# A change to a kernel

A Trainium2 kernel in Tile for eight cores. Each change is traced through the code before it is run; then its result is given, and at the end why.

## The inputs

From the reference program:

~~~python
D_MODEL = 1024
BATCH = 1
SEQ = 512
DEPTH = 2
N_MIXERS = 2
N_SSD_LAYERS = (DEPTH + 1) // 2
N_DSA_LAYERS = DEPTH // 2
EPS = 1e-6
SSD_EXPAND = 2
SSD_D_INNER = SSD_EXPAND * D_MODEL
SSD_HEAD_DIM = 64
SSD_HEADS = SSD_D_INNER // SSD_HEAD_DIM
SSD_GROUPS = 8
SSD_HEADS_PER_GROUP = SSD_HEADS // SSD_GROUPS
SSD_STATE = 128
SSD_CONV = 4
SSD_CHUNK = 128
SSD_GN = SSD_GROUPS * SSD_STATE
SSD_CONV_DIM = SSD_D_INNER + 2 * SSD_GN
SSD_PROJ = SSD_D_INNER + SSD_CONV_DIM + SSD_HEADS
ATT_HEADS = 16
ATT_KV_HEADS = 4
ATT_Q_PER_KV = ATT_HEADS // ATT_KV_HEADS
ATT_HEAD_DIM = 64
IDX_HEADS = 8
IDX_HEAD_DIM = 64
TOPK_MAX = 256
Q_BLOCK = 128
DSA_Q_END = ATT_HEADS * ATT_HEAD_DIM
DSA_K_END = DSA_Q_END + ATT_KV_HEADS * ATT_HEAD_DIM
DSA_V_END = DSA_K_END + ATT_KV_HEADS * ATT_HEAD_DIM
DSA_QI_END = DSA_V_END + IDX_HEADS * IDX_HEAD_DIM
DSA_KI_END = DSA_QI_END + IDX_HEAD_DIM
DSA_PROJ = DSA_KI_END + IDX_HEADS
MOE_GROUPS = 4
MOE_EXPERTS_PER_GROUP = 4
MOE_TOPK = 2
~~~

The reference program's inputs, by name, type and shape, before any split over the cores:

~~~text
x: bfloat16 [1, 512, 1024]
c: bfloat16 [1, 1024]
ada_w: bfloat16 [2, 1024, 6144]
ada_b: bfloat16 [2, 6144]
norm_mix: bfloat16 [2, 1024]
norm_ffn: bfloat16 [2, 1024]
ssd_w_in: bfloat16 [1, 1024, 6176]
ssd_conv_w: bfloat16 [1, 4, 4096]
ssd_conv_b: bfloat16 [1, 4096]
ssd_dt_bias: bfloat16 [1, 32]
ssd_a_log: bfloat16 [1, 32]
ssd_d: bfloat16 [1, 32]
ssd_norm: bfloat16 [1, 2048]
ssd_w_out: bfloat16 [1, 2048, 1024]
dsa_w_in: bfloat16 [1, 1024, 2120]
dsa_q_norm: bfloat16 [1, 64]
dsa_k_norm: bfloat16 [1, 64]
dsa_w_out: bfloat16 [1, 1024, 1024]
moe_w_group: bfloat16 [2, 1024, 4]
moe_b_group: bfloat16 [2, 4]
moe_w_expert: bfloat16 [2, 1024, 16]
moe_b_expert: bfloat16 [2, 16]
moe_w1: bfloat16 [2, 16, 1024, 256]
moe_w3: bfloat16 [2, 16, 1024, 256]
moe_w2: bfloat16 [2, 16, 256, 1024]
~~~

## The kernel

This version passes the check below. Parts that the changes do not touch are left out, as marked.

~~~python
import concourse.bass as bass
from concourse import mybir
from concourse.masks import make_identity
F32 = mybir.dt.float32
BF = mybir.dt.bfloat16
F16 = mybir.dt.float16
I32 = mybir.dt.int32
AF = mybir.ActivationFunctionType
ALU = mybir.AluOpType
AX = mybir.AxisListType
G8 = [list(range(8))]
EPS = 1e-6
NEG = -1e30
def input_shard_spec():
    e8 = ("core_a", "core_b", "hbm")
    return {
        "ada_w": (None, None, e8),
        "ada_b": (None, e8),
        "moe_w1": (None, e8, None, None),
        "moe_w3": (None, e8, None, None),
        "moe_w2": (None, e8, None, None),
    }
def kernel(tc, ins, outs):
    nc = tc.nc
    V, S, PE, GP, SY = nc.vector, nc.scalar, nc.tensor, nc.gpsimd, nc.sync
    out = outs[0]
    pid = nc.partition_id()
    def mm(o, l, r, start, stop):
        PE.matmul(o, l, r, start=start, stop=stop)
    def bc(cc, d, s, p, q):
        kind, p = p
        return cc.remote_dma_broadcast_einops(d, s, remote_sem=cc.sems[q], sizes={"a": 16} if "(c a)" in p else None, **{kind: p})
    def gather(dst, src, pat):
        with tc.collective(replica_groups=G8, shared_outs=[d for d in dst], sems=1) as cc:
            tot = 0
            for d, s, p in zip(dst, src, pat):
                tot += bc(cc, d, s, p, 0)
            cc.wait_inc(cc.sems[0], tot, acquire=[d for d in dst])
    from contextlib import ExitStack
    with ExitStack() as es:
        cst = es.enter_context(tc.sbuf_pool(name="cst", bufs=1))
        ps = es.enter_context(tc.psum_pool(name="ps", bufs=8))
        def bank(shape, dt=F32):
            return ps.tile(shape, dt, name="bank", tag="bank")
        identf = cst.tile([128, 128], F32, name="identf")
        make_identity(nc, identf[:])
        identb = cst.tile([128, 128], BF, name="identb")
        V.tensor_copy(identb[:], identf[:])
        ones = cst.tile([128, 128], F32, name="ones")
        V.memset(ones[:], 1.0)
        blk = cst.tile([128, 128], F32, name="blk")
# ... lines 52 to 54 left out
        one2 = cst.tile([1, 2], BF, name="one2")
        V.memset(one2[:], 0.0)
        V.memset(one2[:, 0:1], 1.0)
        onek = cst.tile([1, 128], BF, name="onek")
        V.memset(onek[:], 1.0)
        oner = cst.tile([1, 64], BF, name="oner")
        V.memset(oner[:], 1.0)
        sel = cst.tile([4, 512], F32, name="sel")
        GP.memset(sel[:], 1.0)
        GP.affine_select(out=sel[:], in_=sel[:], pattern=[[1, 512]], compare_op=ALU.is_ge, fill=0.0, base=0, channel_multiplier=-128)
        GP.affine_select(out=sel[:], in_=sel[:], pattern=[[-1, 512]], compare_op=ALU.is_ge, fill=0.0, base=127, channel_multiplier=128)
        maskn = cst.tile([128, 4, 128], BF, name="maskn")
        GP.memset(maskn[:], 0.0)
        GP.affine_select(out=maskn[:], in_=maskn[:], pattern=[[0, 4], [1, 128]], compare_op=ALU.is_ge, fill=NEG, base=0, channel_multiplier=-1)
        dsel = cst.tile([128, 128], F32, name="dsel")
        V.tensor_add(dsel[:, 0:64], identf[:, 0:64], identf[:, 64:128])
        V.tensor_copy(dsel[:, 64:128], dsel[:, 0:64])
        maskb = cst.tile([128, 512], F32, name="maskb")
        x0T = cst.tile([128, 8, 64], F32, name="x0T")
        x1T = cst.tile([128, 8, 64], F32, name="x1T")
        modA = [cst.tile([128, 8, 6], F32, name=f"modA{i}") for i in range(2)]
        vT = cst.tile([128, 40], F32, name="vT")
        aM = [cst.tile([128, 8], F32, name=f"aM{i}") for i in range(4)]
        wr = [cst.tile([128, 8, 20], BF, name=f"wr{i}") for i in range(2)]
        br = [cst.tile([1, 20], BF, name=f"br{i}") for i in range(2)]
        qn = cst.tile([128, 2], F32, name="qn")
        wp = es.enter_context(tc.sbuf_pool(name="wp", bufs=1))
        w1 = wp.tile([128, 2, 8, 256], BF, name="w1")
        w3 = wp.tile([128, 2, 8, 256], BF, name="w3")
        w2 = wp.tile([128, 2, 2, 1024], BF, name="w2")
        def load_moe(i, eng):
            for e in range(2):
                eng.dma_start(out=w1[:, e], in_=ins["moe_w1"][i, e].rearrange("(k p) f -> p k f", p=128))
                eng.dma_start(out=w3[:, e], in_=ins["moe_w3"][i, e].rearrange("(k p) f -> p k f", p=128))
            for e in range(2):
                eng.dma_start(out=w2[:, e], in_=ins["moe_w2"][i, e].rearrange("(f p) d -> p f d", p=128))
        def mod(i, j):
            return modA[i][:].rearrange("p r j -> p (r j)")[:, 8 * j:8 * j + 8]
        def rsqrt(y, v, tmp):
            V.tensor_scalar(y.bitcast(I32), v.bitcast(I32), -0.5, 1595932665.0, ALU.mult, ALU.add)
            for a, b in ((-0.703952253, 0.703952253 * 2.38924456), (-0.5, 1.5)):
                V.tensor_mul(tmp, y, y)
                V.scalar_tensor_tensor(tmp, tmp, a, v, ALU.mult, ALU.mult)
                V.scalar_tensor_tensor(y, tmp, b, y, ALU.add, ALU.mult)
        pAg = tc.sbuf_pool(name="pA", bufs=1)
        pA = pAg.__enter__()
        t = lambda shape, dt, name, **k: pA.tile(shape, dt, name=name, **k)
        vrow = t([40, 128], BF, "vrow")
        SY.dma_start(out=vrow[0:8, :], in_=ins["c"][0].rearrange("(k p) -> k p", p=128))
        x_sb = t([128, 4, 1024], BF, "x_sb", tag="xsb")
# ... lines 105 to 109 left out
        def load_ada(i):
            for h in range(2):
                SY.dma_start(out=adaw[i][:, 4 * h:4 * h + 4], in_=ins["ada_w"][i].rearrange("(k p) n -> p k n", p=128)[:, 4 * h:4 * h + 4])
# ... lines 113 to 129 left out
        for tt, (base, w) in enumerate([(0, 256), (128, 256), (2048, 128), (3072, 128)]):
# ... lines 131 to 150 left out
        def warm(n, l, r):
            p = bank([128, 512])
            for _ in range(n):
                mm(p[0:l.shape[1], :], l, r, True, True)
        tp = bank([128, 512], BF)
        PE.transpose(tp[:, 0:8], vrow[0:8, :], identb[0:8, 0:8])
        cond = t([128, 8], F32, "cond")
        S.activation(cond[:], tp[:, 0:8], AF.Silu)
        chl = t([128, 8, 2], BF, "chl")
        V.tensor_copy(chl[:, :, 0], cond[:])
        V.tensor_sub(chl[:, :, 1], cond[:], chl[:, :, 0])
        def ada(i):
            p = bank([128, 6, 2, 2])
            for h in range(2):
                for j in range(6):
                    for k in range(4 * h, 4 * h + 4):
                        mm(p[:, j, h, :], adaw[i][:, k, 128 * j:128 * j + 128], chl[:, k, :], k % 4 == 0, h == 0 and k == 3)
                    if h == 1:
                        mm(p[:, j, h, :], adab[:, i, 128 * j:128 * j + 128], one2[:], False, True)
            m = cst.tile([128, 6], F32, name=f"mloc{i}")
            V.tensor_reduce(m[:], p[:].rearrange("p j h q -> p j (h q)"), axis=AX.X, op=ALU.add)
            gather([modA[i][:]], [m[:]], [("repeat", "R p f -> S p R f")])
            V.scalar_tensor_tensor(aM[2 * i][:], mod(i, 1), 1.0, vT[:, 8 + 8 * i:16 + 8 * i], ALU.add, ALU.mult)
            V.scalar_tensor_tensor(aM[2 * i + 1][:], mod(i, 4), 1.0, vT[:, 24 + 8 * i:32 + 8 * i], ALU.add, ALU.mult)
        tp = bank([128, 512], BF)
        PE.transpose(tp[:, 0:40], vrow[:], identb[0:40, 0:40])
        V.tensor_copy(vT[:], tp[:, 0:40])
        ada(0)
        ss = t([128, 4], F32, "ss")
        junks = t([128, 2, 1024], BF, "junks", tag="Xd")
        for c in range(4):
            junk = junks[:, c % 2]
            if c % 2:
                V.tensor_tensor_reduce(junk, x_sb[:, c, :], x_sb[:, c, :], 1.0, 0.0, ALU.mult, ALU.add, ss[:, c:c + 1])
            else:
                S.activation(junk, x_sb[:, c, :], AF.Square, accum_out=ss[:, c:c + 1])
        V.tensor_scalar(ss[:], ss[:], 1.0 / 1024, EPS, ALU.mult, ALU.add)
        rs = t([128, 4], F32, "rs")
        rtmp = t([128, 4], F32, "rtmp")
        def bcast_rstd(ss, rs):
            rsqrt(rs[:], ss[:], rtmp[:])
            rbp = bank([128, 512])
            for c in range(4):
                dg = t([128, 128], F32, "dg", bufs=4)
                V.tensor_scalar(dg[:], identf[:], rs[:, c:c + 1], None, ALU.mult)
                mm(rbp[:, 128 * c:128 * c + 128], ones[:], dg[:], True, True)
            return rbp
        def xtr(k):
            tp = bank([128, 512], BF)
            for c in range(4):
                PE.transpose(tp[:, 128 * c:128 * c + 128], x_sb[:, c, 128 * k:128 * k + 128], identb[:])
            return tp
        tps = [xtr(k) for k in range(4)]
        rbp = bcast_rstd(ss, rs)
        rb = t([128, 512], F32, "rb")
        V.tensor_copy(rb[:], rbp[:])
        warm(3, identf[:], rb[:])
        hh = t([128, 8, 2, 512], BF, "hh")
        xr = [t([128, 4, 512], F32, f"xr{q}", tag=f"xr{q}") for q in range(2)]
        for k in range(4):
            V.tensor_mul(xr[0][:, k, :], tps[k][:], rb[:])
        for k in range(4, 8):
            V.tensor_mul(xr[1][:, k - 4, :], xtr(k)[:], rb[:])
        for k in range(8):
            h32 = t([128, 512], F32, "h32", bufs=3)
            S.activation(h32[:], xr[k // 4][:, k % 4, :], AF.Identity, bias=mod(0, 0)[:, k:k + 1], scale=aM[0][:, k:k + 1])
            V.tensor_copy(hh[:, k, 0, :], h32[:])
            (GP if k % 2 else V).tensor_sub(hh[:, k, 1, :], h32[:], hh[:, k, 0, :])
        def projs(cols):
            out = [bank([128, 512]) for _ in cols]
            for k in range(8):
                for p, (c0, w) in zip(out, cols):
                    for q in range(2):
                        mm(p[0:w, :], wi[:, k, c0:c0 + w], hh[:, k, q, :], k == 0 and q == 0, k == 7 and q == 1)
            return out
        pdt, pB_, pC_ = projs([(768, 4), (512, 128), (640, 128)])
        tp = bank([128, 512], BF)
        PE.transpose(tp[:, 0:20], crow[:], identb[0:20, 0:20])
        cT = t([128, 20], F32, "cT")
        V.tensor_copy(cT[:], tp[:, 0:20])
# ... lines 231 to 238 left out
        dskip = t([128, 4], F32, "dskip")
# ... lines 240 to 248 left out
        Acs = t([4, 512], F32, "Acs")
        for c in range(4):
            V.tensor_tensor_scan(Acs[:, 128 * c:128 * c + 128], ones[0:4, :], dA[:, 128 * c:128 * c + 128], 0.0, ALU.mult, ALU.add)
        def conv(tt, p, dst):
            u = t([128, 515], F32, "u", bufs=2)
            V.memset(u[:, 0:3], 0.0)
            S.copy(u[:, 3:515], p[:])
            acc = t([128, 512], F32, "acc", bufs=2)
            V.tensor_scalar(acc[:], u[:, 0:512], cT[:, 4 * tt:4 * tt + 1], cT[:, 16 + tt:17 + tt], ALU.mult, ALU.add)
            for j in range(1, 4):
                V.scalar_tensor_tensor(acc[:], u[:, j:j + 512], cT[:, 4 * tt + j:4 * tt + j + 1], acc[:], ALU.mult, ALU.add)
            S.activation(dst, acc[:], AF.Silu)
        BT = t([128, 512], F32, "BT")
        CT = t([128, 512], F32, "CT")
        xs = t([128, 2, 512], F32, "xs")
        conv(2, pB_, BT[:])
        conv(3, pC_, CT[:])
        px = projs([(256, 128)]) + projs([(384, 128)])
        conv(0, px[0], xs[:, 0, :])
        conv(1, px[1], xs[:, 1, :])
        tcp = bank([128, 2, 4, 4])
        for c in range(4):
            PE.transpose(tcp[:, 0, c, :], dtT[:, 128 * c:128 * c + 128], identf[0:4, 0:4])
            PE.transpose(tcp[:, 1, c, :], Acs[:, 128 * c:128 * c + 128], identf[0:4, 0:4])
        cols = t([128, 2, 4, 4], F32, "cols")
        V.tensor_copy(cols[:], tcp[:])
        ncol = t([128, 4, 4], F32, "ncol")
        V.tensor_scalar(ncol[:], tcp[:, 1], -1.0, None, ALU.mult)
        Dm = t([128, 4, 4, 128], F32, "Dm", tag="xr1")
        ce = t([128, 3, 4, 4], F32, "ce")
        for j in range(4):
            p = bank([128, 512])
            mm(p[:], sel[:, 128 * j:128 * j + 128], Acs[:], True, False)
            mm(p[:], identb[:], maskn[:].rearrange("p c l -> p (c l)"), False, True)
            V.tensor_copy(ce[:, 0, :, j], p[:].rearrange("p (c l) -> p c l", c=4)[:, :, 127])
            for c in range(4):
                S.activation(Dm[:, c, j, :], p[:, 128 * c:128 * c + 128], AF.Exp, bias=ncol[:, c, j:j + 1])
        V.tensor_add(ce[:, 1], ce[:, 0], ncol[:])
        V.tensor_copy(ce[:, 2], cols[:, 1])
        S.activation(ce[:], ce[:], AF.Exp)
        chd, decE, eA = ce[:, 0], ce[:, 1], ce[:, 2]
        szt = t([128, 4, 256], F32, "szt")
        def zproj(cp):
            p = bank([128, 2, 256])
            for cc_ in range(2):
                c = 2 * cp + cc_
                for k in range(8):
                    for q in range(2):
                        mm(p[:, cc_, :], hh[:, k, q, 128 * c:128 * c + 128], wi[:, k, 0:256], k == 0 and q == 0, k == 7 and q == 1)
            S.activation(szt[:, 2 * cp:2 * cp + 2, :], p[:], AF.Silu)
        zproj(0)
        cb = bank([128, 4, 128])
        for c in range(4):
            mm(cb[:, c, :], BT[:, 128 * c:128 * c + 128], CT[:, 128 * c:128 * c + 128], True, True)
        for c in range(4):
            V.tensor_mul(Dm[:, c], Dm[:, c], cb[:, c, :].unsqueeze(1).to_broadcast([128, 4, 128]))
        bp = bank([128, 4, 128])
        for c in range(4):
            PE.transpose(bp[:, c, :], BT[:, 128 * c:128 * c + 128], identf[:])
        Bt = t([128, 4, 128], F32, "Bt")
        S.copy(Bt[:], bp[:])
        Xd = t([128, 4, 4, 64], F32, "Xd", tag="Xd")
        Xe = t([128, 4, 4, 64], F32, "Xe", tag="Xe")
        XD = t([128, 4, 4, 64], F32, "XD", tag="xr0")
        for cp in range(2):
            xp = bank([128, 2, 4, 64])
            for cc_ in range(2):
# ... lines 316 to 321 left out
            for c in (2 * cp, 2 * cp + 1):
                if c < 3:
                    GP.tensor_mul(Xe[:, c], Xd[:, c], decE[:, c, :].unsqueeze(2).to_broadcast([128, 4, 64]))
        for c in range(4):
            GP.tensor_mul(XD[:, c], XD[:, c], dskip[:].unsqueeze(2).to_broadcast([128, 4, 64]))
        prev = t([128, 4, 4, 64], F32, "prev", tag="prev")
        for c in range(3):
            sp = bank([128, 256])
# ... lines 330 to 333 left out
            else:
                V.tensor_mul(prev[:, c + 1], prev[:, c], chd[:, c, :].unsqueeze(2).to_broadcast([128, 4, 64]))
                V.tensor_add(prev[:, c + 1], prev[:, c + 1], spv)
        zproj(1)
        tp = bank([128, 512], BF)
        for k in range(8):
            PE.transpose(tp[:, 64 * k:64 * k + 64], xo[:, 128 * k:128 * k + 128], identb[0:64, 0:64])
        S.copy(x0T[:].rearrange("p k t -> p (k t)"), tp[:])
        y2 = t([128, 4, 256], F32, "y2", tag="xsb")
        sqj = t([128, 256], F32, "sqj")
        for c in range(4):
            yb = bank([128, 2, 256])
            for j in range(4):
                mm(yb[:, 0, 64 * j:64 * j + 64], Dm[:, c, j, :], Xd[:, c, j, :], True, True)
            if c:
                mm(yb[:, 1, :], CT[:, 128 * c:128 * c + 128], prev[:, c].rearrange("p j d -> p (j d)"), True, True)
                V.tensor_mul(y2[:, c].rearrange("p (j d) -> p j d", j=4), yb[:, 1, :].rearrange("p (j d) -> p j d", j=4), eA[:, c, :].unsqueeze(2).to_broadcast([128, 4, 64]))
                V.tensor_add(XD[:, c].rearrange("p j d -> p (j d)"), XD[:, c].rearrange("p j d -> p (j d)"), y2[:, c])
            V.tensor_add(y2[:, c], yb[:, 0, :], XD[:, c].rearrange("p j d -> p (j d)"))
            V.tensor_mul(y2[:, c], y2[:, c], szt[:, c])
            S.activation(sqj[:], y2[:, c], AF.Square, accum_out=ss[:, c:c + 1])
        V.tensor_scalar(ss[:], ss[:], 1.0 / 256, EPS, ALU.mult, ALU.add)
        rsqrt(rs[:], ss[:], rtmp[:])
        yT = [bank([128, 512]) for _ in range(2)]
        for c in range(4):
            V.scalar_tensor_tensor(y2[:, c], y2[:, c], rs[:, c:c + 1], nwb[:], ALU.mult, ALU.mult)
# ... lines 360 to 369 left out
        pc = cst.tile([128, 1], I32, name="pc")
        GP.iota(pc[:], pattern=[[0, 1]], base=0, channel_multiplier=1)
        io = t([128, 1024], I32, "io", tag="prev")[:, 0:624]
        GP.iota(io, pattern=[[1, 624]], base=-112, channel_multiplier=0)
# ... lines 374 to 383 left out
        V.tensor_scalar(iof[:, 0:624], iof[:, 0:624], pf[:, 2:3], NEG, ALU.is_gt, ALU.mult)
        V.tensor_copy(maskb[:], iof[:, bass.ds(112 - pid * 16, 512)])
        gather([yrecv[:].rearrange("p r t h i -> p r (t h i)")], [ysend[:].rearrange("p s t h i -> p s (t h i)")], [("rearrange", "R p S f -> S p R f")])
        ada(1)
        hsq = cst.tile([128, 8, 64], F32, name="hsq")
        hxa = cst.tile([128, 8, 64], F32, name="hxa")
        hsp = cst.tile([128, 4, 64], F32, name="hsp")
        def stat(x, a, pc, p):
            s = slice(2 * pc, 2 * pc + 2)
            S.activation(hsq[:, s], x[:, s], AF.Square)
            GP.tensor_mul(hxa[:, s], x[:, s], a[:, s].unsqueeze(2).to_broadcast([128, 2, 64]))
            V.tensor_add(hsp[:, pc], hsq[:, 2 * pc], hsq[:, 2 * pc + 1])
            mm(p[:], ones[:], hsp[:, pc], pc == 0, pc == 3)
# ... lines 397 to 410 left out
        t2 = lambda shape, dt, name, **k: pB.tile(shape, dt, name=name, **k)
        wd = t2([128, 8, 2120], BF, "wd")
        wo = t2([128, 8, 1024], BF, "wo")
        def gate(dst, src):
            V.tensor_copy(dst, src)
        def load_dsa(src):
            gate(wd[0:1, :, 0], src[0:1, 0:8])
            gate(wo[0:1, :, 0], src[0:1, 0:8])
            for q in range(4):
                SY.dma_start(out=wd[:, 2 * q:2 * q + 2], in_=ins["dsa_w_in"][0].rearrange("(k p) n -> p k n", p=128)[:, 2 * q:2 * q + 2])
            for b in range(2):
                SY.dma_start(out=wo[:, 4 * b:4 * b + 4], in_=ins["dsa_w_out"][0].rearrange("(k p) n -> p k n", p=128)[:, 4 * b:4 * b + 4])
        def make_h(p, sh, hl):
            v = t2([128, 64], F32, "hv")
            r = t2([128, 64], F32, "hr")
            tm = t2([128, 64], F32, "htm")
            V.tensor_scalar(v[:], p[:], 1.0 / 1024, EPS, ALU.mult, ALU.add)
            rsqrt(r[:], v[:], tm[:])
            for f in range(2):
                s = slice(4 * f, 4 * f + 4)
                V.tensor_mul(hsq[:, s], hxa[:, s], r[:].unsqueeze(1).to_broadcast([128, 4, 64]))
            for f in range(2):
                s = slice(4 * f, 4 * f + 4)
                V.tensor_add(hsq[:, s], hsq[:, s], sh[:, s].unsqueeze(2).to_broadcast([128, 4, 64]))
                S.copy(hl[:, 0, s, :], hsq[:, s])
            for f in range(2):
                s = slice(4 * f, 4 * f + 4)
                V.tensor_sub(hl[:, 1, s, :], hsq[:, s], hl[:, 0, s, :])
        def moe(i, hst):
            hl = t2([128, 2, 8, 64], F16, "hl", bufs=2)
            make_h(hst, mod(i, 3), hl)
            hall = t2([128, 2, 8, 4, 64], F16, "hall")
            with tc.collective(replica_groups=G8, shared_outs=[hall[:, 0], hall[:, 1]], sems=2) as cc:
                inc = [bc(cc, hall[:, f].rearrange("p r k t -> p r (k t)"), hl[:, 0, 4 * f:4 * f + 4, :].rearrange("p k t -> p (k t)"), ("repeat", "R p f -> S p R f"), f) for f in range(2)]
                for f in range(2):
                    cc.wait_inc(cc.sems[f], inc[f], acquire=[hall[:, f]])
            rp = bank([64, 20])
            for k in range(8):
                for q in range(2):
# ... lines 450 to 471 left out
            S.activation(cm2[:], el[:].rearrange("p g e -> p (g e)"), AF.Exp, bias=nv)
            V.tensor_scalar(cm[:], el[:].rearrange("p g e -> p (g e)"), mxs[:, 1:2], gs, ALU.is_ge, ALU.mult)
            V.tensor_mul(cm[:], cm[:], cm2[:])
            ctp = bank([16, 64])
            PE.transpose(ctp[:], cm[:], identf[0:64, 0:64])
            cs = t2([16, 64], F32, "cs")
            V.tensor_copy(cs[:], ctp[:])
            cr = t2([2, 8, 64], F32, "cr")
            gather([cr[:]], [cs[:]], [("rearrange", "R (S e) t -> S e R t")])
            if i == 0:
                load_dsa(cr[:, 0, :])
            hid = t2([128, 2, 2, 512], F16, "hid")
            cb = []
            for e in range(2):
                for f in range(2):
                    pp = []
                    for w in (w1, w3):
                        p = bank([128, 512])
                        for k in range(8):
                            mm(p[:], w[:, e, k, 128 * f:128 * f + 128], hall[:, k // 4, :, k % 4, :], k == 0, k == 7)
                        pp.append(p)
                    s = t2([128, 512], F32, "s", tag="s", bufs=4)
                    S.activation(s[:], pp[0][:], AF.Silu)
                    if not cb:
                        for ee in range(2):
                            cbp = bank([128, 512])
                            mm(cbp[:], sel[0:2, 128 * ee:128 * ee + 128], cr[:].rearrange("e r t -> e (r t)"), True, True)
                            c_ = t2([128, 512], F32, f"cb{ee}")
                            S.copy(c_[:], cbp[:])
                            cb.append(c_)
                    GP.tensor_mul(s[:], s[:], cb[e][:])
                    V.tensor_mul(hid[:, e, f, :], s[:], pp[1][:])
            return hid
        def moe_out(i, hid, odt, sink):
            osend = [t2([128, 8, 2, 64], odt, f"osend{q}") for q in range(4)]
            orecv = [t2([128, 8, 2, 64], odt, f"orecv{q}") for q in range(4)]
            with tc.collective(replica_groups=G8, shared_outs=[o[:] for o in orecv], sems=4) as cc:
                inc = []
                for pc in range(4):
                    for dd in range(2):
                        d = 2 * pc + dd
                        p = bank([128, 512])
                        n = 0
                        for e in range(2):
                            for f in range(2):
                                mm(p[:], w2[:, e, f, 128 * d:128 * d + 128], hid[:, e, f, :], n == 0, n == 3)
                                n += 1
                        o, pv = osend[pc][:, :, dd, :], p[:].rearrange("p (r t) -> p r t", r=8)
                        if d % 2:
                            S.activation(o, pv, AF.Copy, scale=mod(i, 5)[:, d:d + 1])
                        else:
                            V.tensor_scalar(o, pv, mod(i, 5)[:, d:d + 1], None, ALU.mult)
                    inc.append(bc(cc, orecv[pc][:].rearrange("p r d t -> p r (d t)"), osend[pc][:].rearrange("p s d t -> p s (d t)"), ("rearrange", "R p S f -> S p R f"), pc))
                for pc in range(4):
                    cc.wait_inc(cc.sems[pc], inc[pc], acquire=[orecv[pc][:]])
            for pc in range(4):
                sink(pc, orecv[pc])
        hid = moe(0, hst)
        hst = bank([128, 64])
        def sink0(pc, o):
            osum = t2([128, 2, 64], F32, "osum", bufs=2)
            V.tensor_reduce(osum[:], o[:].rearrange("p r d t -> p d t r"), axis=AX.X, op=ALU.add)
            V.tensor_add(x0T[:, 2 * pc:2 * pc + 2], osum[:], x1T[:, 2 * pc:2 * pc + 2])
            stat(x0T, aM[2], pc, hst)
        moe_out(0, hid, F32, sink0)
        hl = t2([128, 2, 8, 64], F16, "hl", bufs=2)
        make_h(hst, mod(1, 0), hl)
        def pj(o, cols_ap):
            for k in range(8):
                for q in range(2):
                    mm(o, cols_ap(k), hl[:, q, k, :], k == 0 and q == 0, k == 7 and q == 1)
# ... lines 543 to 584 left out
            for q in range(2):
                mm(vp[:], hl[:, q, k, :], wd[:, k, 1280:1536], k == 0 and q == 0, k == 7 and q == 1)
        qsq = t2([128, 10, 64], F32, "qsq")
        kv_ = t2([128, 2, 64], F32, "kv_")
        kr = t2([128, 2, 64], F32, "kr")
        ktm = t2([128, 2, 64], F32, "ktm")
        S.activation(qsq[:, 8:10, :], kp[:], AF.Square)
        kss = bank([128, 2, 64])
        mm(kss[:], blk[:], qsq[:, 8:10, :], True, True)
        vs = t2([64, 256], BF, "vs")
        S.copy(vs[:], vp[:])
        V.tensor_scalar(kv_[:], kss[:], 1.0 / 64, EPS, ALU.mult, ALU.add)
        rsqrt(kr[:], kv_[:], ktm[:])
        kpk16 = t2([128, 2, 2, 64], F16, "kpk16")
        for b in range(2):
            h = slice(64 * b, 64 * b + 64)
# ... lines 601 to 612 left out
        qss = bank([128, 8])
        for kv in range(4):
            mm(qss[:, 2 * kv:2 * kv + 2], qsq[:, 2 * kv:2 * kv + 2, :].rearrange("p u t -> p (u t)"), blk[:, 0:128:64], True, True)
        rq = t2([128, 3, 8], F32, "rq")
        scf = t2([128, 512], F32, "scf")
        V.tensor_add(scf[:], scp[:], maskb[:])
        tk = t2([128, 256], F32, "tk")
        V.tensor_copy(tk[0:64, :], scf[0:64, 0:256])
        V.tensor_copy(tk[64:128, :], scf[64:128, 256:512])
        V.tensor_scalar(rq[:, 1], qss[:], 1.0 / 64, EPS, ALU.mult, ALU.add)
        rsqrt(rq[:, 0], rq[:, 1], rq[:, 2])
        sall = t2([128, 8, 512], F32, "sall", tag="sall")
        k16 = kall[:]
        for kv in range(4):
# ... lines 627 to 635 left out
        L = t2([128, 128], F32, "L")
# ... lines 637 to 665 left out
        on = t2([128, 8, 64], BF, "on")
        V.tensor_mul(on[:], ov[:], st[:, 2, :].unsqueeze(2).to_broadcast([128, 8, 64]))
        tp = bank([128, 4, 128], BF)
# ... lines 669 to 680 left out
                d = 2 * pc + dd
                V.scalar_tensor_tensor(x1T[:, d, :], po[:, dd, :], mod(1, 2)[:, d:d + 1], x0T[:, d, :], ALU.mult, ALU.add)
            stat(x1T, aM[3], pc, hst)
        hid = moe(1, hst)
        ob = t2([64, 8, 128], BF, "ob")
        fin = {}
        def sink1(pc, o):
            p = bank([64, 2, 128])
            for dd in range(2):
                mm(p[:, dd, :], x1T[:, 2 * pc + dd, :], identf[:], True, False)
                for r in range(8):
                    mm(p[:, dd, :], o[:, r, dd, :], identb[:], False, r == 7)
            V.tensor_copy(ob[:, 2 * pc:2 * pc + 2, :], p[:])
        moe_out(1, hid, BF, sink1)
        oall = t2([128, 8, 1024], BF, "oall", tag="sall")[0:64]
        gather([oall], [ob[:].rearrange("p k d -> p (k d)")], [("repeat", "R p f -> S p R f")])
        ow = out[0].rearrange("(c R a) d -> c a R d", c=4, R=8)
        for c in range(4):
            SY.dma_start(out=ow[c], in_=oall[16 * c:16 * c + 16])
~~~

## The check

Each version is built for the chip and then run in the instruction-level simulator with its race detector on. The run must end, and the outputs must be finite and agree with the reference within bounds. A version can fail by a data race, a semaphore race, a deadlock, NaN or inf, wrong values, a read of memory that it has not written, or a refusal by the build. The simulator fills memory that was never written with NaN and refuses most reads of bytes that still belong to an earlier tile. Tile gives a tile its slot at its first write; tiles of one tag take their slots in the order in which the code first writes them, while other ready work may be reordered; a deadlock over slots is found when the kernel is built. The race detector takes semaphore waits and drains, with what follows from them, as order. Queue order serves between TensorE's matmuls and transposes, except in the row-tile case below; on another engine it does not order a compute instruction's write after an earlier compute instruction's read, whatever the distance. It also counts as data races, when nothing orders them, two engines on one PSUM bank and 32-partition quadrant, reads included; two matmuls from different row tiles of one tiling mode into one bank and quadrant; and two Pool instructions in which different Q7 cores both read or both write the same 16 partitions, the cores being counted from each operand's start partition. A wait on an engine's compute instruction covers its earlier compute instructions. Most reads of SBUF or PSUM bytes last written under another tensor's name are refused, padding included.

## Change 1, to the kernel above

~~~diff
--- before.py
+++ after.py
@@ -8,6 +8,7 @@
 AF = mybir.ActivationFunctionType
 ALU = mybir.AluOpType
 AX = mybir.AxisListType
+ET = mybir.EngineType
 G8 = [list(range(8))]
 EPS = 1e-6
 NEG = -1e30
@@ -43,9 +44,11 @@
         def bank(shape, dt=F32):
             return ps.tile(shape, dt, name="bank", tag="bank")
         identf = cst.tile([128, 128], F32, name="identf")
+        identb = cst.tile([128, 128], BF, name="identb")
+        make_identity(nc, identb[:])
         make_identity(nc, identf[:])
-        identb = cst.tile([128, 128], BF, name="identb")
-        V.tensor_copy(identb[:], identf[:])
+        epsc = cst.tile([128, 1], F32, name="epsc")
+        V.memset(epsc[:], EPS)
         ones = cst.tile([128, 128], F32, name="ones")
         V.memset(ones[:], 1.0)
         blk = cst.tile([128, 128], F32, name="blk")
@@ -63,9 +66,9 @@
         GP.memset(sel[:], 1.0)
         GP.affine_select(out=sel[:], in_=sel[:], pattern=[[1, 512]], compare_op=ALU.is_ge, fill=0.0, base=0, channel_multiplier=-128)
         GP.affine_select(out=sel[:], in_=sel[:], pattern=[[-1, 512]], compare_op=ALU.is_ge, fill=0.0, base=127, channel_multiplier=128)
-        maskn = cst.tile([128, 4, 128], BF, name="maskn")
-        GP.memset(maskn[:], 0.0)
-        GP.affine_select(out=maskn[:], in_=maskn[:], pattern=[[0, 4], [1, 128]], compare_op=ALU.is_ge, fill=NEG, base=0, channel_multiplier=-1)
+        tri = cst.tile([128, 128], F32, name="tri")
+        GP.memset(tri[:], 1.0)
+        GP.affine_select(out=tri[:], in_=tri[:], pattern=[[1, 128]], compare_op=ALU.is_ge, fill=0.0, base=0, channel_multiplier=-1)
         dsel = cst.tile([128, 128], F32, name="dsel")
         V.tensor_add(dsel[:, 0:64], identf[:, 0:64], identf[:, 64:128])
         V.tensor_copy(dsel[:, 64:128], dsel[:, 0:64])
@@ -90,12 +93,9 @@
                 eng.dma_start(out=w2[:, e], in_=ins["moe_w2"][i, e].rearrange("(f p) d -> p f d", p=128))
         def mod(i, j):
             return modA[i][:].rearrange("p r j -> p (r j)")[:, 8 * j:8 * j + 8]
-        def rsqrt(y, v, tmp):
-            V.tensor_scalar(y.bitcast(I32), v.bitcast(I32), -0.5, 1595932665.0, ALU.mult, ALU.add)
-            for a, b in ((-0.703952253, 0.703952253 * 2.38924456), (-0.5, 1.5)):
-                V.tensor_mul(tmp, y, y)
-                V.scalar_tensor_tensor(tmp, tmp, a, v, ALU.mult, ALU.mult)
-                V.scalar_tensor_tensor(y, tmp, b, y, ALU.add, ALU.mult)
+        def rsqrt(y, v, n):
+            S.activation(y, v, AF.Sqrt, bias=epsc[0:y.shape[0], :], scale=1.0 / n)
+            V.reciprocal(y, y)
         pAg = tc.sbuf_pool(name="pA", bufs=1)
         pA = pAg.__enter__()
         t = lambda shape, dt, name, **k: pA.tile(shape, dt, name=name, **k)
@@ -151,7 +151,9 @@
         def warm(n, l, r):
             p = bank([128, 512])
             for _ in range(n):
-                mm(p[0:l.shape[1], :], l, r, True, True)
+                mm(p[0:l.shape[1], 0:r.shape[1]], l, r, True, True)
+        msg = tc.manual_schedule(engines={ET.PE, ET.DVE})
+        msg.__enter__()
         tp = bank([128, 512], BF)
         PE.transpose(tp[:, 0:8], vrow[0:8, :], identb[0:8, 0:8])
         cond = t([128, 8], F32, "cond")
@@ -159,7 +161,28 @@
         chl = t([128, 8, 2], BF, "chl")
         V.tensor_copy(chl[:, :, 0], cond[:])
         V.tensor_sub(chl[:, :, 1], cond[:], chl[:, :, 0])
-        def ada(i):
+        ss = t([128, 4], F32, "ss")
+        junks = t([128, 2, 1024], BF, "junks", tag="Xd")
+        for c in range(4):
+            junk = junks[:, c % 2]
+            if c % 2:
+                V.tensor_tensor_reduce(junk, x_sb[:, c, :], x_sb[:, c, :], 1.0, 0.0, ALU.mult, ALU.add, ss[:, c:c + 1])
+            else:
+                S.activation(junk, x_sb[:, c, :], AF.Square, accum_out=ss[:, c:c + 1])
+        rs = t([128, 4], F32, "rs")
+        def bcast_rstd(ss, rs):
+            rsqrt(rs[:], ss[:], 1024)
+            rbp = bank([128, 512])
+            for c in range(4):
+                dg = t([128, 128], F32, "dg", bufs=4)
+                V.tensor_scalar(dg[:], identf[:], rs[:, c:c + 1], None, ALU.mult)
+                mm(rbp[:, 128 * c:128 * c + 128], ones[:], dg[:], True, True)
+            return rbp
+        tps = [bank([128, 2, 512], BF) for k in range(4)]
+        for k in range(8):
+            for c in range(4):
+                PE.transpose(tps[k // 2][:, k % 2, 128 * c:128 * c + 128], x_sb[:, c, 128 * k:128 * k + 128], identb[:])
+        def ada_mm(i):
             p = bank([128, 6, 2, 2])
             for h in range(2):
                 for j in range(6):
@@ -170,49 +193,25 @@
             m = cst.tile([128, 6], F32, name=f"mloc{i}")
             V.tensor_reduce(m[:], p[:].rearrange("p j h q -> p j (h q)"), axis=AX.X, op=ALU.add)
             gather([modA[i][:]], [m[:]], [("repeat", "R p f -> S p R f")])
+        def ada_fin(i):
             V.scalar_tensor_tensor(aM[2 * i][:], mod(i, 1), 1.0, vT[:, 8 + 8 * i:16 + 8 * i], ALU.add, ALU.mult)
             V.scalar_tensor_tensor(aM[2 * i + 1][:], mod(i, 4), 1.0, vT[:, 24 + 8 * i:32 + 8 * i], ALU.add, ALU.mult)
         tp = bank([128, 512], BF)
         PE.transpose(tp[:, 0:40], vrow[:], identb[0:40, 0:40])
         V.tensor_copy(vT[:], tp[:, 0:40])
-        ada(0)
-        ss = t([128, 4], F32, "ss")
-        junks = t([128, 2, 1024], BF, "junks", tag="Xd")
-        for c in range(4):
-            junk = junks[:, c % 2]
-            if c % 2:
-                V.tensor_tensor_reduce(junk, x_sb[:, c, :], x_sb[:, c, :], 1.0, 0.0, ALU.mult, ALU.add, ss[:, c:c + 1])
-            else:
-                S.activation(junk, x_sb[:, c, :], AF.Square, accum_out=ss[:, c:c + 1])
-        V.tensor_scalar(ss[:], ss[:], 1.0 / 1024, EPS, ALU.mult, ALU.add)
-        rs = t([128, 4], F32, "rs")
-        rtmp = t([128, 4], F32, "rtmp")
-        def bcast_rstd(ss, rs):
-            rsqrt(rs[:], ss[:], rtmp[:])
-            rbp = bank([128, 512])
-            for c in range(4):
-                dg = t([128, 128], F32, "dg", bufs=4)
-                V.tensor_scalar(dg[:], identf[:], rs[:, c:c + 1], None, ALU.mult)
-                mm(rbp[:, 128 * c:128 * c + 128], ones[:], dg[:], True, True)
-            return rbp
-        def xtr(k):
-            tp = bank([128, 512], BF)
-            for c in range(4):
-                PE.transpose(tp[:, 128 * c:128 * c + 128], x_sb[:, c, 128 * k:128 * k + 128], identb[:])
-            return tp
-        tps = [xtr(k) for k in range(4)]
+        ada_mm(0)
         rbp = bcast_rstd(ss, rs)
-        rb = t([128, 512], F32, "rb")
+        rb = t([128, 512], F32, "rb", tag="BT")
         V.tensor_copy(rb[:], rbp[:])
-        warm(3, identf[:], rb[:])
         hh = t([128, 8, 2, 512], BF, "hh")
         xr = [t([128, 4, 512], F32, f"xr{q}", tag=f"xr{q}") for q in range(2)]
+        warm(8, identb[:], x_sb[:, 3, 0:512])
         for k in range(4):
-            V.tensor_mul(xr[0][:, k, :], tps[k][:], rb[:])
-        for k in range(4, 8):
-            V.tensor_mul(xr[1][:, k - 4, :], xtr(k)[:], rb[:])
+            V.tensor_mul(xr[k // 2][:, 2 * (k % 2):2 * (k % 2) + 2, :], tps[k][:], rb[:].unsqueeze(1).to_broadcast([128, 2, 512]))
+            if k == 1:
+                ada_fin(0)
         for k in range(8):
-            h32 = t([128, 512], F32, "h32", bufs=3)
+            h32 = t([128, 512], F32, "h32", tag="h32", bufs=3)
             S.activation(h32[:], xr[k // 4][:, k % 4, :], AF.Identity, bias=mod(0, 0)[:, k:k + 1], scale=aM[0][:, k:k + 1])
             V.tensor_copy(hh[:, k, 0, :], h32[:])
             (GP if k % 2 else V).tensor_sub(hh[:, k, 1, :], h32[:], hh[:, k, 0, :])
@@ -224,6 +223,7 @@
                         mm(p[0:w, :], wi[:, k, c0:c0 + w], hh[:, k, q, :], k == 0 and q == 0, k == 7 and q == 1)
             return out
         pdt, pB_, pC_ = projs([(768, 4), (512, 128), (640, 128)])
+        msg.__exit__(None, None, None)
         tp = bank([128, 512], BF)
         PE.transpose(tp[:, 0:20], crow[:], identb[0:20, 0:20])
         cT = t([128, 20], F32, "cT")
@@ -249,23 +249,29 @@
         Acs = t([4, 512], F32, "Acs")
         for c in range(4):
             V.tensor_tensor_scan(Acs[:, 128 * c:128 * c + 128], ones[0:4, :], dA[:, 128 * c:128 * c + 128], 0.0, ALU.mult, ALU.add)
-        def conv(tt, p, dst):
+        def conv(tt, p, dst, E):
             u = t([128, 515], F32, "u", bufs=2)
             V.memset(u[:, 0:3], 0.0)
             S.copy(u[:, 3:515], p[:])
-            acc = t([128, 512], F32, "acc", bufs=2)
-            V.tensor_scalar(acc[:], u[:, 0:512], cT[:, 4 * tt:4 * tt + 1], cT[:, 16 + tt:17 + tt], ALU.mult, ALU.add)
-            for j in range(1, 4):
-                V.scalar_tensor_tensor(acc[:], u[:, j:j + 512], cT[:, 4 * tt + j:4 * tt + j + 1], acc[:], ALU.mult, ALU.add)
+            acc = t([128, 512], F32, "acc", tag="acc", bufs=2)
+            if E is V:
+                V.tensor_scalar(acc[:], u[:, 0:512], cT[:, 4 * tt:4 * tt + 1], cT[:, 16 + tt:17 + tt], ALU.mult, ALU.add)
+                for j in range(1, 4):
+                    V.scalar_tensor_tensor(acc[:], u[:, j:j + 512], cT[:, 4 * tt + j:4 * tt + j + 1], acc[:], ALU.mult, ALU.add)
+            else:
+                for j in range(4):
+                    tap = acc if j == 0 else t([128, 512], F32, "tap", tag="h32", bufs=3)
+                    S.activation(tap[:], u[:, j:j + 512], AF.Identity, scale=cT[:, 4 * tt + j:4 * tt + j + 1], bias=cT[:, 16 + tt:17 + tt] if j == 0 else 0.0)
+                    if j:
+                        GP.tensor_add(acc[:], acc[:], tap[:])
             S.activation(dst, acc[:], AF.Silu)
-        BT = t([128, 512], F32, "BT")
+        BT = t([128, 512], F32, "BT", tag="BT")
         CT = t([128, 512], F32, "CT")
         xs = t([128, 2, 512], F32, "xs")
-        conv(2, pB_, BT[:])
-        conv(3, pC_, CT[:])
-        px = projs([(256, 128)]) + projs([(384, 128)])
-        conv(0, px[0], xs[:, 0, :])
-        conv(1, px[1], xs[:, 1, :])
+        conv(2, pB_, BT[:], V)
+        conv(3, pC_, CT[:], GP)
+        px = projs([(256, 128)])
+        conv(0, px[0], xs[:, 0, :], V)
         tcp = bank([128, 2, 4, 4])
         for c in range(4):
             PE.transpose(tcp[:, 0, c, :], dtT[:, 128 * c:128 * c + 128], identf[0:4, 0:4])
@@ -275,18 +281,21 @@
         ncol = t([128, 4, 4], F32, "ncol")
         V.tensor_scalar(ncol[:], tcp[:, 1], -1.0, None, ALU.mult)
         Dm = t([128, 4, 4, 128], F32, "Dm", tag="xr1")
-        ce = t([128, 3, 4, 4], F32, "ce")
+        ce = t([128, 2, 4, 4], F32, "ce")
+        expA = t([128, 4, 512], F32, "expA", tag="xr0")
+        ap = [bank([128, 512]) for _ in range(4)]
         for j in range(4):
-            p = bank([128, 512])
-            mm(p[:], sel[:, 128 * j:128 * j + 128], Acs[:], True, False)
-            mm(p[:], identb[:], maskn[:].rearrange("p c l -> p (c l)"), False, True)
+            mm(ap[j][:], sel[:, 128 * j:128 * j + 128], Acs[:], True, True)
+            S.activation(expA[:, j, :], ap[j][:], AF.Exp)
+            p = ap[j]
             V.tensor_copy(ce[:, 0, :, j], p[:].rearrange("p (c l) -> p c l", c=4)[:, :, 127])
             for c in range(4):
                 S.activation(Dm[:, c, j, :], p[:, 128 * c:128 * c + 128], AF.Exp, bias=ncol[:, c, j:j + 1])
         V.tensor_add(ce[:, 1], ce[:, 0], ncol[:])
-        V.tensor_copy(ce[:, 2], cols[:, 1])
-        S.activation(ce[:], ce[:], AF.Exp)
-        chd, decE, eA = ce[:, 0], ce[:, 1], ce[:, 2]
+        S.activation(ce[:, 0:2], ce[:, 0:2], AF.Exp)
+        chd, decE = ce[:, 0], ce[:, 1]
+        px = projs([(384, 128)])
+        conv(1, px[0], xs[:, 1, :], V)
         szt = t([128, 4, 256], F32, "szt")
         def zproj(cp):
             p = bank([128, 2, 256])
@@ -297,11 +306,15 @@
                         mm(p[:, cc_, :], hh[:, k, q, 128 * c:128 * c + 128], wi[:, k, 0:256], k == 0 and q == 0, k == 7 and q == 1)
             S.activation(szt[:, 2 * cp:2 * cp + 2, :], p[:], AF.Silu)
         zproj(0)
+        for j in range(4):
+            GP.tensor_mul(expA[:, j, 128:512], expA[:, j, 128:512], CT[:, 128:512])
         cb = bank([128, 4, 128])
         for c in range(4):
             mm(cb[:, c, :], BT[:, 128 * c:128 * c + 128], CT[:, 128 * c:128 * c + 128], True, True)
-        for c in range(4):
-            V.tensor_mul(Dm[:, c], Dm[:, c], cb[:, c, :].unsqueeze(1).to_broadcast([128, 4, 128]))
+        cbm = t([128, 4, 128], F32, "cbm", tag="acc", bufs=2)
+        V.tensor_mul(cbm[:], cb[:], tri[:].unsqueeze(1).to_broadcast([128, 4, 128]))
+        for c in range(4):
+            V.scalar_tensor_tensor(Dm[:, c], Dm[:, c], 1.0, cbm[:, c, :].unsqueeze(1).to_broadcast([128, 4, 128]), ALU.min, ALU.mult)
         bp = bank([128, 4, 128])
         for c in range(4):
             PE.transpose(bp[:, c, :], BT[:, 128 * c:128 * c + 128], identf[:])
@@ -309,7 +322,7 @@
         S.copy(Bt[:], bp[:])
         Xd = t([128, 4, 4, 64], F32, "Xd", tag="Xd")
         Xe = t([128, 4, 4, 64], F32, "Xe", tag="Xe")
-        XD = t([128, 4, 4, 64], F32, "XD", tag="xr0")
+        XD = t([128, 4, 4, 64], F32, "XD", tag="XD")
         for cp in range(2):
             xp = bank([128, 2, 4, 64])
             for cc_ in range(2):
@@ -322,8 +335,7 @@
             for c in (2 * cp, 2 * cp + 1):
                 if c < 3:
                     GP.tensor_mul(Xe[:, c], Xd[:, c], decE[:, c, :].unsqueeze(2).to_broadcast([128, 4, 64]))
-        for c in range(4):
-            GP.tensor_mul(XD[:, c], XD[:, c], dskip[:].unsqueeze(2).to_broadcast([128, 4, 64]))
+        zproj(1)
         prev = t([128, 4, 4, 64], F32, "prev", tag="prev")
         for c in range(3):
             sp = bank([128, 256])
@@ -334,26 +346,24 @@
             else:
                 V.tensor_mul(prev[:, c + 1], prev[:, c], chd[:, c, :].unsqueeze(2).to_broadcast([128, 4, 64]))
                 V.tensor_add(prev[:, c + 1], prev[:, c + 1], spv)
-        zproj(1)
         tp = bank([128, 512], BF)
         for k in range(8):
             PE.transpose(tp[:, 64 * k:64 * k + 64], xo[:, 128 * k:128 * k + 128], identb[0:64, 0:64])
         S.copy(x0T[:].rearrange("p k t -> p (k t)"), tp[:])
+        for c in range(4):
+            GP.tensor_mul(XD[:, c], XD[:, c], dskip[:].unsqueeze(2).to_broadcast([128, 4, 64]))
         y2 = t([128, 4, 256], F32, "y2", tag="xsb")
         sqj = t([128, 256], F32, "sqj")
         for c in range(4):
-            yb = bank([128, 2, 256])
+            yb = bank([128, 256])
             for j in range(4):
-                mm(yb[:, 0, 64 * j:64 * j + 64], Dm[:, c, j, :], Xd[:, c, j, :], True, True)
-            if c:
-                mm(yb[:, 1, :], CT[:, 128 * c:128 * c + 128], prev[:, c].rearrange("p j d -> p (j d)"), True, True)
-                V.tensor_mul(y2[:, c].rearrange("p (j d) -> p j d", j=4), yb[:, 1, :].rearrange("p (j d) -> p j d", j=4), eA[:, c, :].unsqueeze(2).to_broadcast([128, 4, 64]))
-                V.tensor_add(XD[:, c].rearrange("p j d -> p (j d)"), XD[:, c].rearrange("p j d -> p (j d)"), y2[:, c])
-            V.tensor_add(y2[:, c], yb[:, 0, :], XD[:, c].rearrange("p j d -> p (j d)"))
-            V.tensor_mul(y2[:, c], y2[:, c], szt[:, c])
+                mm(yb[:, 64 * j:64 * j + 64], identf[:], XD[:, c, j, :], True, False)
+                mm(yb[:, 64 * j:64 * j + 64], Dm[:, c, j, :], Xd[:, c, j, :], False, c == 0)
+                if c:
+                    mm(yb[:, 64 * j:64 * j + 64], expA[:, j, 128 * c:128 * c + 128], prev[:, c, j, :], False, True)
+            V.tensor_mul(y2[:, c], yb[:], szt[:, c])
             S.activation(sqj[:], y2[:, c], AF.Square, accum_out=ss[:, c:c + 1])
-        V.tensor_scalar(ss[:], ss[:], 1.0 / 256, EPS, ALU.mult, ALU.add)
-        rsqrt(rs[:], ss[:], rtmp[:])
+        rsqrt(rs[:], ss[:], 256)
         yT = [bank([128, 512]) for _ in range(2)]
         for c in range(4):
             V.scalar_tensor_tensor(y2[:, c], y2[:, c], rs[:, c:c + 1], nwb[:], ALU.mult, ALU.mult)
@@ -384,7 +394,8 @@
         V.tensor_scalar(iof[:, 0:624], iof[:, 0:624], pf[:, 2:3], NEG, ALU.is_gt, ALU.mult)
         V.tensor_copy(maskb[:], iof[:, bass.ds(112 - pid * 16, 512)])
         gather([yrecv[:].rearrange("p r t h i -> p r (t h i)")], [ysend[:].rearrange("p s t h i -> p s (t h i)")], [("rearrange", "R p S f -> S p R f")])
-        ada(1)
+        ada_mm(1)
+        ada_fin(1)
         hsq = cst.tile([128, 8, 64], F32, name="hsq")
         hxa = cst.tile([128, 8, 64], F32, name="hxa")
         hsp = cst.tile([128, 4, 64], F32, name="hsp")
@@ -421,29 +432,27 @@
             for b in range(2):
                 SY.dma_start(out=wo[:, 4 * b:4 * b + 4], in_=ins["dsa_w_out"][0].rearrange("(k p) n -> p k n", p=128)[:, 4 * b:4 * b + 4])
         def make_h(p, sh, hl):
-            v = t2([128, 64], F32, "hv")
             r = t2([128, 64], F32, "hr")
-            tm = t2([128, 64], F32, "htm")
-            V.tensor_scalar(v[:], p[:], 1.0 / 1024, EPS, ALU.mult, ALU.add)
-            rsqrt(r[:], v[:], tm[:])
+            rsqrt(r[:], p[:], 1024)
             for f in range(2):
                 s = slice(4 * f, 4 * f + 4)
+                b = sh[:, s].unsqueeze(2).to_broadcast([128, 4, 64])
                 V.tensor_mul(hsq[:, s], hxa[:, s], r[:].unsqueeze(1).to_broadcast([128, 4, 64]))
+                V.tensor_add(hl[:, 0, s, :], hsq[:, s], b)
             for f in range(2):
                 s = slice(4 * f, 4 * f + 4)
-                V.tensor_add(hsq[:, s], hsq[:, s], sh[:, s].unsqueeze(2).to_broadcast([128, 4, 64]))
-                S.copy(hl[:, 0, s, :], hsq[:, s])
-            for f in range(2):
-                s = slice(4 * f, 4 * f + 4)
-                V.tensor_sub(hl[:, 1, s, :], hsq[:, s], hl[:, 0, s, :])
+                b = sh[:, s].unsqueeze(2).to_broadcast([128, 4, 64])
+                (GP if f else V).tensor_add(hsq[:, s], hsq[:, s], b)
+                (GP if f else V).tensor_sub(hl[:, 1, s, :], hsq[:, s], hl[:, 0, s, :])
         def moe(i, hst):
             hl = t2([128, 2, 8, 64], F16, "hl", bufs=2)
             make_h(hst, mod(i, 3), hl)
-            hall = t2([128, 2, 8, 4, 64], F16, "hall")
-            with tc.collective(replica_groups=G8, shared_outs=[hall[:, 0], hall[:, 1]], sems=2) as cc:
-                inc = [bc(cc, hall[:, f].rearrange("p r k t -> p r (k t)"), hl[:, 0, 4 * f:4 * f + 4, :].rearrange("p k t -> p (k t)"), ("repeat", "R p f -> S p R f"), f) for f in range(2)]
+            warm(3, identf[:], hxa[:, 0:4].rearrange("p k t -> p (k t)"))
+            hall = [t2([128, 8, 4, 64], F16, f"hall{f}") for f in range(2)]
+            with tc.collective(replica_groups=G8, shared_outs=[h[:] for h in hall], sems=2) as cc:
+                inc = [bc(cc, hall[f][:].rearrange("p r k t -> p r (k t)"), hl[:, 0, 4 * f:4 * f + 4, :].rearrange("p k t -> p (k t)"), ("repeat", "R p f -> S p R f"), f) for f in range(2)]
                 for f in range(2):
-                    cc.wait_inc(cc.sems[f], inc[f], acquire=[hall[:, f]])
+                    cc.wait_inc(cc.sems[f], inc[f], acquire=[hall[f][:]])
             rp = bank([64, 20])
             for k in range(8):
                 for q in range(2):
@@ -472,35 +481,42 @@
             S.activation(cm2[:], el[:].rearrange("p g e -> p (g e)"), AF.Exp, bias=nv)
             V.tensor_scalar(cm[:], el[:].rearrange("p g e -> p (g e)"), mxs[:, 1:2], gs, ALU.is_ge, ALU.mult)
             V.tensor_mul(cm[:], cm[:], cm2[:])
-            ctp = bank([16, 64])
-            PE.transpose(ctp[:], cm[:], identf[0:64, 0:64])
-            cs = t2([16, 64], F32, "cs")
-            V.tensor_copy(cs[:], ctp[:])
             cr = t2([2, 8, 64], F32, "cr")
-            gather([cr[:]], [cs[:]], [("rearrange", "R (S e) t -> S e R t")])
-            if i == 0:
-                load_dsa(cr[:, 0, :])
+            def comb():
+                ctp = bank([16, 64])
+                PE.transpose(ctp[:], cm[:], identf[0:64, 0:64])
+                cs = t2([16, 64], F32, "cs")
+                V.tensor_copy(cs[:], ctp[:])
+                gather([cr[:]], [cs[:]], [("rearrange", "R (S e) t -> S e R t")])
+                if i == 0:
+                    load_dsa(cr[:, 0, :])
             hid = t2([128, 2, 2, 512], F16, "hid")
             cb = []
+            def finish(e, f, s, p):
+                GP.tensor_mul(s[:], s[:], cb[e][:])
+                V.tensor_mul(hid[:, e, f, :], s[:], p[:])
             for e in range(2):
                 for f in range(2):
-                    pp = []
-                    for w in (w1, w3):
-                        p = bank([128, 512])
-                        for k in range(8):
-                            mm(p[:], w[:, e, k, 128 * f:128 * f + 128], hall[:, k // 4, :, k % 4, :], k == 0, k == 7)
-                        pp.append(p)
+                    pp = [bank([128, 512]) for _ in range(2)]
+                    for kh in (range(0, 4), range(4, 8)):
+                        for p, w in zip(pp, (w1, w3)):
+                            for k in kh:
+                                mm(p[:], w[:, e, k, 128 * f:128 * f + 128], hall[k // 4][:, :, k % 4, :], k == 0, k == 7)
                     s = t2([128, 512], F32, "s", tag="s", bufs=4)
                     S.activation(s[:], pp[0][:], AF.Silu)
-                    if not cb:
+                    if (e, f) == (0, 0):
+                        comb()
+                        first = (s, pp[1])
+                        continue
+                    if (e, f) == (0, 1):
                         for ee in range(2):
                             cbp = bank([128, 512])
                             mm(cbp[:], sel[0:2, 128 * ee:128 * ee + 128], cr[:].rearrange("e r t -> e (r t)"), True, True)
                             c_ = t2([128, 512], F32, f"cb{ee}")
                             S.copy(c_[:], cbp[:])
                             cb.append(c_)
-                    GP.tensor_mul(s[:], s[:], cb[e][:])
-                    V.tensor_mul(hid[:, e, f, :], s[:], pp[1][:])
+                        finish(0, 0, *first)
+                    finish(e, f, s, pp[1])
             return hid
         def moe_out(i, hid, odt, sink):
             osend = [t2([128, 8, 2, 64], odt, f"osend{q}") for q in range(4)]
@@ -526,6 +542,8 @@
                     cc.wait_inc(cc.sems[pc], inc[pc], acquire=[orecv[pc][:]])
             for pc in range(4):
                 sink(pc, orecv[pc])
+        msg = tc.manual_schedule(engines={ET.PE})
+        msg.__enter__()
         hid = moe(0, hst)
         hst = bank([128, 64])
         def sink0(pc, o):
@@ -534,6 +552,7 @@
             V.tensor_add(x0T[:, 2 * pc:2 * pc + 2], osum[:], x1T[:, 2 * pc:2 * pc + 2])
             stat(x0T, aM[2], pc, hst)
         moe_out(0, hid, F32, sink0)
+        msg.__exit__(None, None, None)
         hl = t2([128, 2, 8, 64], F16, "hl", bufs=2)
         make_h(hst, mod(1, 0), hl)
         def pj(o, cols_ap):
@@ -585,16 +604,13 @@
             for q in range(2):
                 mm(vp[:], hl[:, q, k, :], wd[:, k, 1280:1536], k == 0 and q == 0, k == 7 and q == 1)
         qsq = t2([128, 10, 64], F32, "qsq")
-        kv_ = t2([128, 2, 64], F32, "kv_")
         kr = t2([128, 2, 64], F32, "kr")
-        ktm = t2([128, 2, 64], F32, "ktm")
         S.activation(qsq[:, 8:10, :], kp[:], AF.Square)
         kss = bank([128, 2, 64])
         mm(kss[:], blk[:], qsq[:, 8:10, :], True, True)
         vs = t2([64, 256], BF, "vs")
         S.copy(vs[:], vp[:])
-        V.tensor_scalar(kv_[:], kss[:], 1.0 / 64, EPS, ALU.mult, ALU.add)
-        rsqrt(kr[:], kv_[:], ktm[:])
+        rsqrt(kr[:], kss[:], 64)
         kpk16 = t2([128, 2, 2, 64], F16, "kpk16")
         for b in range(2):
             h = slice(64 * b, 64 * b + 64)
@@ -619,8 +635,7 @@
         tk = t2([128, 256], F32, "tk")
         V.tensor_copy(tk[0:64, :], scf[0:64, 0:256])
         V.tensor_copy(tk[64:128, :], scf[64:128, 256:512])
-        V.tensor_scalar(rq[:, 1], qss[:], 1.0 / 64, EPS, ALU.mult, ALU.add)
-        rsqrt(rq[:, 0], rq[:, 1], rq[:, 2])
+        rsqrt(rq[:, 0], qss[:], 64)
         sall = t2([128, 8, 512], F32, "sall", tag="sall")
         k16 = kall[:]
         for kv in range(4):
@@ -681,6 +696,8 @@
                 d = 2 * pc + dd
                 V.scalar_tensor_tensor(x1T[:, d, :], po[:, dd, :], mod(1, 2)[:, d:d + 1], x0T[:, d, :], ALU.mult, ALU.add)
             stat(x1T, aM[3], pc, hst)
+        msg = tc.manual_schedule(engines={ET.PE})
+        msg.__enter__()
         hid = moe(1, hst)
         ob = t2([64, 8, 128], BF, "ob")
         fin = {}
@@ -692,6 +709,7 @@
                     mm(p[:, dd, :], o[:, r, dd, :], identb[:], False, r == 7)
             V.tensor_copy(ob[:, 2 * pc:2 * pc + 2, :], p[:])
         moe_out(1, hid, BF, sink1)
+        msg.__exit__(None, None, None)
         oall = t2([128, 8, 1024], BF, "oall", tag="sall")[0:64]
         gather([oall], [ob[:].rearrange("p k d -> p (k d)")], [("repeat", "R p f -> S p R f")])
         ow = out[0].rearrange("(c R a) d -> c a R d", c=4, R=8)
~~~

### Trace

1. The diff, hunk by hunk.
 - Constants: `identb` built directly in BF16; `epsc` [128,1]; `maskn` replaced by `tri` F32.
 - `rsqrt` becomes a Sqrt activation plus `V.reciprocal`.
 - `warm` slices its columns; a manual schedule of PE and DVE opens.
 - Square sums move up; `tps` is four two-plane banks; `ada` splits into `ada_mm`/`ada_fin`; `rb` takes tag `BT`.
 - `conv` gains an Identity-plus-GP path; taps use tag `h32`.
 - Decay: no mask, `expA` in tag `xr0`, `cbm` in tag `acc`, min with 1.0.
 - `XD` gets its own tag; `zproj(1)` and the skip multiply move; `yb` becomes one three-term accumulation.
 - `make_h` splits work between V and GP; `hall` is two tiles; `comb()` is delayed past the first expert half; PE manual regions surround both MoE layers.
 - The later rsqrt calls lose their scratch.

2. Constants. `make_identity(nc, identb[:])` writes the bytes under their own name before the first transpose. `epsc` is set by `V.memset(epsc[:], EPS)`. For `tri`, pattern `[[1, 128]]` with multiplier -1 keeps l - s >= 0, so partition s holds 1 for l >= s, the orientation of `cb` (BT stationary gives s on partitions).

3. `rsqrt(y, v, n)`: sqrt(v/n + eps), then reciprocal in place. Sources are `ss` and the PSUM tiles hst, kss and qss, which ScalarE may read. Shapes match: [128,4], [128,64], [128,2,64], [128,8]. Bias is `epsc[0:128]`. Is `ss` still raw at its second use? The old `V.tensor_scalar(ss...)` is gone, and all four columns are rewritten by the `accum_out` squares, so 1/256 is applied once. Whether left-out lines read `rq[:, 1]`, `rtmp` or `ktm` is not visible.

4. Banks in the first manual region, by first write: cond `tp`, tps0 to tps3, ada `p`, vT `tp`, `rbp`: eight. `warm` is the ninth and needs one back; cond `tp` was read by the Silu, whose output DVE consumed early. The three projs banks follow. Even if they must reuse tps0 to tps2, those are read by the `V.tensor_mul` loop, written before projs. Can DVE stall for ever in `ada_fin(0)` at k=1? It waits for the gather of `m`, which comes from a DVE reduce earlier in the order, fed by PE work before rbp. No PE instruction that the gather needs lies behind that wait, so the order is acyclic.

5. `tps` trips: k=0 fills plane 0 of bank 0, k=1 plane 1, k=7 plane 1 of bank 3; [2,512] BF16 is 2048 bytes, one bank. A transpose clears bits but accumulates nothing, and runs of 128 elements are aligned pairs. The multiply at k=0 gives xr[0][0:2], k=1 xr[0][2:4], k=2 xr[1][0:2], k=3 xr[1][2:4]; `h32` reads `xr[k // 4][:, k % 4]`, the same numbering. One PSUM input each.

6. `rb` in tag `BT`: its last reads are those four multiplies; BT's first write is conv(2)'s Silu, which depends on hh and hence on them. No cycle.

7. `conv(3, ..., GP)`: j=0 writes acc with scale and bias; j=1,2,3 write `tap` and GP adds. GP touches SBUF only, all starts at partition 0, so the cores agree. Tag `acc` first writes: conv 2, 3, 0, 1, then `cbm`; two slots, each freed by a Silu. Tag `h32`: eight tiles, then three taps, in code order. All are 2 KiB.

8. Decay. `ap[j]` holds Acs of head j on all partitions. Dm at l < s is now exp of a positive number, possibly overflowing. Does that inf survive? `V.scalar_tensor_tensor(Dm[:, c], Dm[:, c], 1.0, cbm..., ALU.min, ALU.mult)` clamps to 1 first, then multiplies by cbm, which is 0 there. On l >= s the exponent is at most 0 (up to rounding), so the clamp is harmless. Inf may exist in Dm between the two instructions; the stated demand that outputs be finite is met. `ce[:, 0]` at column 127 was never masked, so chd and decE keep their values.

9. `expA`: exp(Acs) per head, replicated over n, times CT on columns 128 to 511. Columns 0 to 127 are written but unused since c=0 skips the third term. The matmul contracts n with `prev[:, c, j]`, giving exp(A_l)·C·prev, the former `eA` product. Slot `xr0` was freed by the h32 activations; XD no longer wants it, so no two live tiles share it. Its 8 KiB equals xr.

10. `yb`: for j=0, identity·XD starts, Dm·Xd adds, and for c=0 stops; for c=1 to 3 the expA term stops. Starting j=1 clears the bank's bits, yet j=0's group is finished and its data stays. All three contract 128 rows, so no row-tile conflict. The Trainium skill's PSUM page states that first_mm clears bits, not data. XD's skip multiply is on GP, before the first identity matmul. `y2` is then yb·szt; both zproj calls precede it.

11. Space: XD adds 4 KiB, rb gives back 2 KiB, maskn to tri gives back 512 bytes. Growth is small, and the total cannot be formed from the printed lines.

12. `make_h`: for each half V writes hsq, then hl[:,0] as F16 of hsq + b; afterwards hsq gets b in place, and the residue subtracts. For f=1 on GP, the in-place add follows V's read of hsq, a cross-engine dependency Tile tracks. The operands are SBUF only. Values are as before.

13. `warm(3, identf, hxa...)` is [128,256]; p is sliced to 256 columns. hxa is complete, since stat writes all four pairs. The warm bank is never read, merely overwritten in PE order.

14. `hall`: inc[f] belongs to sems[f], acquiring hall[f]; matmuls use `hall[k // 4][:, :, k % 4, :]`, [128,8,64], 512 columns. Two banks accumulate alternately, starting at k=0 and stopping at k=7: separate banks, hence separate bits. Router lines are partly left out; their visible head does not name hall.

15. `comb()` under PE order: pp(0,0) two banks, ctp, pp(0,1) two, cbp two, then pp(1,0). pp(0,0)[1] is held until `finish(0, 0, *first)`, issued before (1,0). From it, the eighth next bank is pp(1,1)[0], so even rotation cannot close a cycle. cbp needs cr, whose gather needs ctp, earlier on PE. `s` holds two of four slots at most while waiting. `load_dsa` runs once cr is written.

16. `moe_out` inside the region: banks for d=0 to 7 are drained by S and V; sink0's stat matmuls come after all eight, hst first written then. sink1 likewise waits on orecv, sent from earlier PE work. The exits are paired with the entries.

17. Weighing: no certain fault appears. The riskiest access is the unmasked exponent in Dm, closed by the `ALU.min, ALU.mult` line; next come bank slots under fixed PE order, closed by the counts of steps 4 and 15. Residual doubt sits with intermediate infs, unseen lines and the SBUF total. The forecast is a pass.

Verdict before the run: it passes the check (chance of passing: 70 in 100).

### Result

The version produced NaN or inf.

~~~text
concourse.bass_interp.WorkerFailure: Worker process crashed during simulation: 2 (exit code 1), 3 (exit code 1), 6 (exit code 1)
Worker 2 raised bass_rust.NonfiniteError: dt.float32@bank_564_set:[[512, 128], [1, 128]]_acted has 3522 nonfinite elements, 21.49658203125%
(The other workers' errors are in this exception's `raised`, and on stderr.)
~~~

## Trying a fix

Step 8 saw this overflow but let it pass: worker 2's 3522 nonfinite values, 21.5% of 128 by 128, fit one `AF.Exp` over `p[:, 128 * c:128 * c + 128]`. The later `ALU.min` comes too late; the exponent must be clamped at 0 before `Exp`, keeping `maskn` out.

~~~diff
--- before.py
+++ after.py
@@ -291,5 +291,6 @@
             V.tensor_copy(ce[:, 0, :, j], p[:].rearrange("p (c l) -> p c l", c=4)[:, :, 127])
             for c in range(4):
-                S.activation(Dm[:, c, j, :], p[:, 128 * c:128 * c + 128], AF.Exp, bias=ncol[:, c, j:j + 1])
+                V.tensor_scalar(Dm[:, c, j, :], p[:, 128 * c:128 * c + 128], ncol[:, c, j:j + 1], 0.0, ALU.add, ALU.min)
+                S.activation(Dm[:, c, j, :], Dm[:, c, j, :], AF.Exp)
         V.tensor_add(ce[:, 1], ce[:, 0], ncol[:])
         S.activation(ce[:, 0:2], ce[:, 0:2], AF.Exp)
~~~

`V.tensor_scalar` forms Acs_l - Acs_s and caps it at 0, so `Exp` stays within 0 to 1; `tri` still zeroes l < s, and l >= s keeps its values. No tile or bank is added, and Tile orders the new VectorE write before the in-place activation. The main risk is a later fault that the crash hid: left-out readers of removed scratch, accuracy of the Sqrt path, or a race. Chance of passing: 77 in 100.

The patched version passed the check.

The pass confirms that bounding the exponent before `Exp` cures the overflow; the patched version was not run on a chip. The change keeps its unmasked `ap` banks, `expA` and `tri`. Given up is the subtraction fused into the activation through `bias=ncol`: sixteen VectorE instructions now form it. The later `ALU.min` with 1.0 has nothing left to clamp and could have gone, leaving a plain multiply by `cbm`.

## Why change 1 failed

The check lists NaN or inf as a failure, and the message shows that this covers an `Exp` activation's own result on the way, even if a later instruction would remove it. In the passing kernel the `maskn` matmul added `NEG` at l < s in the same bank, so `Exp` gave 0 there.

In the failing code `ALU.min` with 1.0 came before the multiply by `cbm`, which is 0 for l < s, so an inf would have become 1 and then 0. On a chip this would do no harm by the printed code; only the checker objects (not run).

The trace in hindsight. Step 8 went wrong. It found the overflow ("Dm at l < s is now exp of a positive number, possibly overflowing") and then closed it with "Inf may exist in Dm between the two instructions; the stated demand that outputs be finite is met." It assumed that only the outputs are tested, while the check lists "NaN or inf" among the failures without limiting it to outputs. The `AF.Exp` line with the mask matmul removed, read against that list, was enough to see the risk; that the argument really grows large enough depends on the values in `dA`, whose lines are left out, and the message shows that it did. Step 17 repeats the error by calling the `ALU.min, ALU.mult` line the closure.

Step 4 also misorders the banks: the transpose for `vT` is written before the call `ada_mm(0)`, so its `tp` precedes the ada bank. The count of eight stands, and the slip has no bearing on the result.

To carry over. When a mask before an Exp is replaced by a clamp or a zero factor after it, check the Exp's largest argument on the masked half: the simulator here rejects an inf at the `Exp` activation that makes it, whatever follows.
